# A change to a kernel

A Trainium2 kernel in raw Bass. Each change is traced through the code before it is run; then its result is given, and at the end why.

## The inputs

From the reference program:

~~~python
D_MODEL = 1024
BATCH = 1
SEQ = 512
DEPTH = 1
N_META = 16
POOL_WIDTH = D_MODEL // 2
POOL_WINDOWS = (2, 4, 8, 16)
POOL_GROUP = POOL_WIDTH // len(POOL_WINDOWS)
N_HEADS = 8
HEAD_DIM = 64
ATTN_WIDTH = N_HEADS * HEAD_DIM
Q_BLOCK = 128
RMS_EPS = 1e-6
IN_SIZES = (POOL_WIDTH, POOL_WIDTH, ATTN_WIDTH, ATTN_WIDTH, ATTN_WIDTH, ATTN_WIDTH, N_HEADS, D_MODEL, D_MODEL)
N_IN = 2 * POOL_WIDTH + 4 * ATTN_WIDTH + N_HEADS + 2 * D_MODEL
N_HEADS_2 = D_MODEL // HEAD_DIM
N_SB_HEADS = N_HEADS_2 // 2
N_CA_HEADS = N_HEADS_2 - N_SB_HEADS
D_SB = N_SB_HEADS * HEAD_DIM
D_CA = N_CA_HEADS * HEAD_DIM
D_IN = 3 * D_SB + 3 * D_CA
D_FF = 4 * D_MODEL
CHUNK = 64
LEFT_CHUNKS = 8
BAND = (LEFT_CHUNKS + 1) * CHUNK
REL_CLIP = 128
N_REL = 2 * REL_CLIP + 1
EPS = 1e-6
NEG_INF = -1e30
_drawn_inputs = setup_inputs
def setup_inputs(seed=0):
    out = dict(first_inputs(seed))
    for name, value in second_inputs(seed + 1).items():
        if name != "x":
            out[name + "_2"] = value
    return out
def setup_inputs(seed=0):
    import zlib
    import numpy as np
    out = dict(_drawn_inputs(seed))
    spreads = {}
    factors = {'meta_tokens': 3.465,
     'norm_g': 6.23,
     'final_norm_g': 2.872,
     'g_norm1_2': 8.0,
     'g_q_2': 8.0,
     'g_k_2': 8.0,
     'rel_bias_2': 8.0,
     'g_norm2_2': 8.0,
     'b_ada_2': 3.408}
    for name, (base, spread) in spreads.items():
        noise = np.random.default_rng([zlib.crc32(name.encode()), seed]).standard_normal(out[name].shape)
        drawn = base * np.exp(spread * noise) if base else spread * noise
        out[name] = __import__('jax').numpy.asarray(drawn.astype(out[name].dtype))
    for name, factor in factors.items():
        out[name] = (out[name] * factor).astype(out[name].dtype)
    return out
~~~

## The kernel

This version passes the check below. Parts that the changes do not touch are left out, as marked.

~~~python
from contextlib import ExitStack
import concourse.bass as bass
from concourse import mybir
F32 = mybir.dt.float32
F32R = mybir.dt.float32r
ALU = mybir.AluOpType
ACT = mybir.ActivationFunctionType
AX = mybir.AxisListType
D = 1024
SEQ = 512
META = 16
TOK = META + SEQ
# ... lines 13 to 17 left out
ORDER_1 = (("qk", 0), ("qk", 1), ("uz", 0), ("qk", 2), ("uz", 1), ("qk", 3), ("uz", 2), ("uz", 3))
def plan():
    out = [("rows", "w_in", kh, C_V) for kh in range(2)]
    out += [("cols", "w_in", C_ZA + 256 * j, C_ZA + 256 * j + 128) for j in range(2)]
    for kind, p in ORDER_1:
        a, b = (C_Q, C_K) if kind == "qk" else (C_ZP, C_U)
# ... lines 24 to 27 left out
    for ch in range(2):
        for kh in range(2):
            out.append(("rows", "w_out", kh, 512 * ch))
    out += [("rows", "w_in_2", kh, 2560) for kh in range(2)]
    for p in range(4):
        out.append(("cols", "w_in_2", 1536 + 128 * p, 2048 + 128 * p))
    out += [("rows", "w_in_2", kh, 1024) for kh in range(2)]
    for p in range(4):
        out.append(("cols", "w_in_2", 128 * p, 512 + 128 * p))
    for ch in range(2):
        for kh in (1, 0):
            out.append(("rows", "w_o_2", kh, 512 * ch))
    for q in range(4):
        for j in range(4):
            out.append(("cols", "w1_2", 1024 * q + 256 * j, 1024 * q + 256 * j + 128))
        for ch in range(2):
            for kh in range(2):
                out.append(("rows", "w2_2", 2 * q + kh, 512 * ch))
    return out
FG, CA, SB = range(8), range(8, 16), range(16, 24)
LAST_J = {h: -1 if h in FG else 0 for h in range(24)}
def n_score(h, i):
    return 4 * h + 4 - i
def n_turn(h, j):
    return (5 * h if h in FG else 40 + 4 * (h - 8)) + 4 - j
def pieces_of(heads):
    out = []
    for n, h in enumerate([*heads, None]):
        scores = [] if h is None else [("S", h, i) for i in (3, 2, 1, 0)]
        if n:
            g = heads[n - 1]
            blocks = range(3, LAST_J[g] - 1, -1)
            for j in blocks:
                out.append(("T", g, j))
                if scores:
                    out.append(scores.pop(0))
            out += [("V", g, j) for j in blocks]
        out += scores + ([None] * 4 if n == 0 else [])
    return out
AGE = dict(logits=1, max=2, exp=3, rcp=4, norm=5, sig=1, scan=3, weight=4, ph=1, pl=2, half=1, both=2, oh=3, ol=4,
           gate=3, oh_fg=4, ol_fg=5)
def beats_of(pieces, per_step, ready):
    flat, first = [], []
    for g, n in enumerate(per_step):
        first.append(len(flat))
        for _ in range(n):
            flat.append(pieces.pop(0) if pieces and ready(pieces[0]) <= g else None)
    first.append(len(flat))
    return flat + pieces + [None] * 12, first
def program(nc, x, xcols, wall, wf, poolw, params, fng, wada, crow_in, rel, out):
    units = plan()
    crows = nc.dram_tensor("c_rows", (8, TOK), F32, kind="Internal").ap()
    kept = nc.dram_tensor("x_kept", (4, 128, D), F32, kind="Internal").ap()
    gates = nc.dram_tensor("gate_rows", (2, D), F32, kind="Internal").ap()
    NW = len(units)
    W_V, W_ZA, W_1, W_G = 0, 2, 4, 12
    W_OUT = 24
    W_VCA, W_CA, W_VSB, W_SB, W_O, W_MLP = 28, 30, 34, 36, 40, 44
    over = [("half", 1), ("v", 5), ("za", 2), ("za", 4)] + [("ku", m + 1) for m in range(8)]
    for e_ in range(4):
        over += [("g", 4 * e_ + 2), ("g", 4 * e_ + 4), ("up", 4 * e_ + 4)]
    over += [("half", 2), ("out", 4), ("out", 8), ("out", 8), ("vca", 4), ("vca", 4)]
    over += [("pq", 2 * p + 2) for p in range(4)] + [("half", 3), ("vsb", 4)] + [("pq", 2 * p + 10) for p in range(4)]
# ... lines 91 to 95 left out
    before = {W_OUT + 3: ("up", 16), W_VCA: ("up", 16), W_VCA + 1: over[W_OUT + 1], W_CA: over[W_OUT + 2],
              W_CA + 1: over[W_VCA + 1], W_MLP: ("value", n_turn(23, 0)), W_MLP + 2: over[W_O + 2]}
    for w_ in range(NH, NW):
        before.setdefault(w_, over[w_ - NH])
    with ExitStack() as ctx:
        def sb(name, shape, dt=F32, where=ctx):
            return where.enter_context(nc.sbuf_tensor(name, shape, dt))
        psum = ctx.enter_context(nc.psum_tensor("psum", [128, 8, 512], F32))
        bank = [psum[:, i, :] for i in range(8)]
# ... lines 105 to 174 left out
        qk = sb("qk", [128, 2, 2, SEQ], where=b2a)
# ... lines 176 to 195 left out
        def sems(of, *names):
            return {n: ctx.enter_context(nc.semaphore(of + n)) for n in names}
# ... lines 198 to 202 left out
        a = sems("act_", "wh", "sq0", "hh0", "rb", "hn", "wfh", "v", "f", "crow", "za", "qh", "kh", "z", "u", "zs", "yh", "g", "mh",
                 "n1", "xk", "hh1", "vca", "sq", "ln", "sq_s", "vsb", "n3", "hh2", "r", "sh",
                 "exp", "norm", "sig", "sig1", "turn", "o", "oh")
        v = sems("dve_", "wl", "acc", "ss0", "dg", "xn0", "hl0", "hn", "wfl", "v", "f", "scan", "crow", "cc", "za", "u", "y", "yz", "yl", "m",
                 "ml", "tile", "mod", "ada", "x1", "yk", "xn1", "t1", "hl1", "vca", "q", "qn", "ql", "kl", "vsb", "x2", "xn2", "t2", "hl2",
# ... lines 208 to 219 left out
        f_qk = {p: m for m, (kind, p) in enumerate(ORDER_1) if kind == "qk"}
        beats_f, first_f = beats_of(pieces_of(FG), [0] * 16 + [1] * 112 + [1, 2] * 16,
                                    lambda x: 0 if x is None else 16 * (f_qk[x[1] // 2] + 1) + 7)
        steps_s = 188
        beats_s, first_s = beats_of(
            pieces_of(CA) + pieces_of(SB), [1, 1, 1, 1, 2] * 22 + [1, 1] + [1, 2] * 24 + [2] * 7 + [4] * 5 + [1] * 16,
            lambda x: 0 if x is None else 16 * (x[1] // 2 - 4) + 33 if x[1] in CA else 16 * (x[1] // 2 - 8 + 7) + 9 - 2 * (x[1] > 21))
# ... lines 227 to 263 left out
        def scores_at(h, i):
            m, n = META if h in FG else 0, 128 * (i + 1)
            if m + n > 512:
                return psum[:, 4:6, :].rearrange("p a b -> p (a b)")[:, 512 - (m + n) // 2:512 + (m + n) // 2]
# ... lines 268 to 273 left out
        def ends(x):
            return x is not None and x[0] == "V" and x[2] == LAST_J[x[1]]
# ... lines 276 to 326 left out
        VCA_BANK, TURN_BANK = (0, 1, 2, 6), ((4, 5), (7, 3))
        block = ctx.enter_context(nc.Block())
        @block.sync
        def _(e):
            todo = [1]
            def loads_to(last):
                while todo[0] <= min(last, len(units) - 1):
                    n = todo[0]
                    todo[0] += 1
                    if n >= NR:
                        e.wait_ge(v["wl"], 4 * (n - NR) + 4)
                    e.dma_start(raw[:, n % NR, :], wall[n]).then_inc(d[f"w{n % NR}"], 16)
            for kt in range(8):
                e.dma_start(xt[:, kt, :], xcols[kt]).then_inc(d[f"x{kt}"], 16)
            loads_to(5)
            e.wait_ge(v["scan"], 1)
            e.dma_start(crows, fc[0:8, :]).then_inc(d["c"], 16)
            e.wait_ge(d["c"], 16)
            def row_of_c(h):
                if h > 1:
                    e.wait_ge(v["score"], n_score(h - 2, 0))
# ... lines 348 to 359 stand in the diff
            row_of_c(1)
            loads_to(7)
            for m in range(10):
                for b_ in range(first_f[16 * m], first_f[16 * m + 16]):
                    x_ = beats_f[b_]
# ... lines 365 to 372 stand in the diff
                e.dma_start(x1[:, i, :], x[128 * i:128 * i + 128, :]).then_inc(d[f"x{i}"], 16)
            e.dma_start(gf[:, :], fng.to_broadcast([128, D])).then_inc(d["gf"], 16)
            loads_to(W_OUT + 3 + NR)
            for i in range(4):
                e.wait_ge(a["xk"], i + 1)
                e.dma_start(kept[i], x1[:, i, :]).then_inc(d[f"x{4 + i}"], 16)
            def table(h):
                if h > 9:
                    e.wait_ge(v["score"], n_score(h - 2, 0))
                e.dma_start(bt[h % 2], rel[h - 8]).then_inc(d[f"bt{h % 2}"], 16)
            e.wait_ge(v["m"], 24)
            table(8)
            table(9)
            loads_to(W_CA + NR)
            for m in range(10):
                if 1 <= m < 5:
                    twice(3 + m)
                for b_ in range(first_s[16 * m], first_s[16 * m + 16]):
                    x_ = beats_s[b_]
                    if x_ and x_[0] == "S" and x_[2] == 0 and x_[1] + 2 in CA:
                        table(x_[1] + 2)
                loads_to(W_CA + m + 1 + NR)
                if m >= 6:
                    twice(2 + m)
# ... lines 397 to 403 left out
        def _(e):
            def upper(w, c):
# ... lines 406 to 413 left out
                e.activation(home(w)[0][:, 512 * c:512 * c + 512], raw_of(w, c), ACT.Copy).then_inc(a["wh"], 1)
            def slot(w, s_):
                for c in upper_at(w, s_):
                    upper(w + 1, c)
            def first_unit(c, n, done):
                part = slice(512 * c, 512 * (c + n))
                e.dma_start(raw[:, 0, part], wall[0][:, part]).then_inc(d[done], 16)
            def h_raw(kt):
# ... lines 422 to 424 left out
                e.activation(hh[:, kt, 0:TOK], xt[:, kt, :], ACT.Copy, scale=c_ng[:, kt:kt + 1]).then_inc(a["hh0"], 1)
# ... lines 426 to 429 left out
            def h_first(kt):
# ... lines 431 to 435 left out
                e.activation(hh[:, kt, 0:TOK], xt[:, kt, :], ACT.Copy, scale=c_ng[:, kt:kt + 1]).then_inc(a["hn"], 1)
            def values(i):
# ... lines 438 to 441 left out
                e.activation(v2[0:r, i, :, 0:64], bank[i if i < 4 else 7][0:r, :].rearrange("p (h c) -> p h c", h=8),
                             ACT.Copy, scale=sm[0:r, 48 + i:49 + i]).then_inc(a["v"], 1)
# ... lines 444 to 448 left out
            upper(0, 0)
            h_raw(0)
            upper(0, 1)
# ... lines 452 to 454 left out
            upper(0, 2)
            h_raw(2)
            squares_0(2)
            upper(0, 3)
# ... lines 459 to 462 left out
            for kt in range(4, 8):
                h_raw(kt)
                squares_0(kt)
                upper(1, kt - 4)
            e.wait_ge(d["wf"], 16)
            e.activation(wfh[:, :, :], wfb[:, :, :], ACT.Copy).then_inc(a["wfh"], 1)
# ... lines 469 to 471 left out
            for c in range(4):
                upper(2, c)
            values(3)
            e.wait_ge(t["rb"], 1)
            e.activation(rs[:, :], psum[:, 5:7, :].rearrange("p a b -> p (a b)")[:, 496:1024],
                         ACT.Copy).then_inc(a["rb"], 1)
# ... lines 478 to 484 left out
            for j in range(2):
                for s_ in range(8):
                    slot(W_ZA + j, s_)
                    if j == 1 and s_ == 6:
                        for kt in range(4):
                            h_first(kt)
                    if s_ % 4 == 3 and not (j == 1 and s_ == 7):
                        n = 2 * j + s_ // 4
                        e.wait_ge(v["za"], 2 * n + 1)
                        e.activation(tmp[:, n % 2, :], za[:, n, :], ACT.Sigmoid).then_inc(a["za"], 1)
            for kt in range(4, 8):
                h_first(kt)
            e.wait_ge(v["za"], 7)
            e.activation(tmp[:, 1, :], za[:, 3, :], ACT.Sigmoid).then_inc(a["za"], 1)
            def queries(p, src, scale, parts=(0, 1)):
                upper = stacks(p)
                if p > 1 and 0 in parts:
                    e.wait_ge(t["score"], 8 * p - 8)
                for i in parts:
                    e.activation(upper[i][64 * i:64 * i + 64, :], src[64 * i:64 * i + 64, :], ACT.Copy,
                                 scale=scale).then_inc(a["qh"], 1)
# ... lines 506 to 515 stand in the diff
                e.activation(block_p(h, i), block_p(h, i), ACT.Exp, bias=nmx, accum_out=su).then_inc(a["exp"], 1)
            def normalize(h, i):
                mx, su, nmx = small(h, i)
                e.wait_ge(v["rcp"], n_score(h, i))
                e.activation(block_p(h, i), block_p(h, i), ACT.Copy, scale=mx).then_inc(a["norm"], 1)
            def sigmoids(h, i):
                n = 128 * (i + 1)
                gg = gb[n_score(h, i) % 2]
                e.wait_ge(t["score"], n_score(h, i))
                e.wait_ge(t["turn"], n_turn(h - 2, 0))
                e.activation(block_p(h, i), scores_at(h, i), ACT.Sigmoid).then_inc(a["sig"], 1)
                if n_sb(h, i) > 2:
                    e.wait_ge(v["pw"], n_sb(h, i) - 2)
                else:
                    e.wait_ge(v["m"], 24)
                e.activation(gg[:, 512 - n:512], scores_at(h, i), ACT.Sigmoid, scale=-1.0).then_inc(a["sig1"], 1)
            def turned(h, j):
                _, ph, _, _, _ = head(h)
                rows, w_ = (128 if j >= 0 else META), 512 - 128 * max(j, 0)
                bk, _ = turn_bank[n_turn(h, j)]
                e.wait_ge(t["turn"], n_turn(h, j))
                if h == 8:
# ... lines 538 to 540 left out
                e.activation(ph[0:rows, PT[j]:PT[j] + w_], bank[bk][0:rows, 0:w_], ACT.Copy).then_inc(a["turn"], 1)
            def half_out(h):
# ... lines 543 to 545 left out
                e.activation(tmp[0:64, 0, :], out_bank(h)[64:128, :], ACT.Copy).then_inc(a["o"], 1)
            def out_upper(h):
# ... lines 548 to 553 left out
                e.activation(ah[:, y, :], tmp[:, 1, :], ACT.Copy).then_inc(a["oh"], 1)
# ... lines 555 to 559 left out
                if ends(x_ := at(AGE["oh_fg"])) and x_[1] in FG and x_[1] % 2:
                    out_upper(x_[1])
                if ends(x_ := at(AGE["oh"])) and x_[1] not in FG and x_[1] % 2:
                    out_upper(x_[1])
                if (x_ := at(AGE["exp"])) and x_[0] == "S" and x_[1] not in SB:
                    exp(*x_[1:])
                if (x_ := at(AGE["sig"])) and x_[0] == "S" and x_[1] in SB:
                    sigmoids(*x_[1:])
                if (x_ := at(AGE["ph"])) and x_[0] == "T":
                    turned(*x_[1:])
                if ends(x_ := at(AGE["half"])):
                    half_out(x_[1])
            def pool_gate(p, part):
                if part == 0:
                    e.wait_ge(v["y"], p + 1)
                    e.activation(z_raw[p], z_raw[p], ACT.Sigmoid).then_inc(a["zs"], 1)
                else:
                    e.wait_ge(v["yz"], p + 1)
                    e.wait_ge(t["score"], n_score(7, 0))
                    e.activation(ah[:, p, :], y_raw[p], ACT.Copy).then_inc(a["yh"], 1)
            for n in range(steps_f):
# ... lines 581 to 586 stand in the diff
                    if n == (129, 132, 135, 139)[p]:
                        pool_gate(p, 0)
                    if n == (131, 134, 137, 141)[p]:
                        pool_gate(p, 1)
                if w < W_G and k == 7:
                    kind, p = ORDER_1[n // 16]
                    e.wait_ge(t["qz"], n // 16 + 1)
                    if kind == "qk":
                        queries(p, bank[0], 0.125)
                    else:
                        if p == 0:
                            e.wait_ge(d["c"], 16)
                            e.wait_ge(t["tpc"], 1)
                        e.activation(z_raw[p], bank[0], ACT.Copy).then_inc(a["z"], 1)
                elif w < W_G and k == 15:
# ... lines 602 to 608 stand in the diff
                        e.activation(ub.rearrange("p (a b) -> p a b", a=2), psum[:, 1:3, 0:264],
                                     ACT.Copy).then_inc(a["u"], 1)
                elif k % 8 == 7:
                    i = (n - 128) // 8
                    e.wait_ge(t["g"], i + 1)
                    e.wait_ge(v["yz"], i + 1)
                    e.activation(sg[:, i, :], bank[i % 3], ACT.Sigmoid).then_inc(a["g"], 1)
            for b_ in range(first_f[steps_f], end_f):
                beat(beats_f, b_)
            e.wait_ge(d["crow"], 16)
            e.activation(products, crow, ACT.Sigmoid).then_inc(a["crow"], 1)
            for ee in range(4):
                for dd in range(2):
                    w = W_G + 3 * ee + dd
                    if ee == 0:
                        continue
                    for s_ in range(8):
                        slot(w, s_)
                        if s_ % 4 == 3:
                            i = 4 * ee + 2 * dd + s_ // 4
                            e.wait_ge(t["g"], i + 1)
# ... lines 630 to 633 left out
                for s_ in range(8):
                    slot(w, s_)
                    if s_ % 4 == 3:
# ... lines 637 to 641 left out
                        e.activation(mh[:, n, :], two[:, 0, :], ACT.Copy).then_inc(a["mh"], 1)
            for s_ in range(8):
                slot(W_OUT, s_)
            for c in range(4):
                upper(W_OUT + 2, c)
            for c in range(4):
                upper(W_OUT + 3, c)
# ... lines 649 to 657 left out
            def keep(i):
                e.wait_ge(g["rs1"], 3 * i + 3)
                e.activation(x1[:, i, :], scaled[:, i % 2, :], ACT.Copy, scale=sm[:, 128 + 2 * i:129 + 2 * i]).then_inc(a["xk"], 1)
            def h_upper(i, b):
# ... lines 662 to 664 left out
                e.activation(hh[:, 4 * b:4 * b + 4, META + 128 * i:META + 128 * i + 128],
                             two[:, b, :].rearrange("p (k c) -> p k c", k=4), ACT.Copy).then_inc(a["hh1"], 1)
            def vca(i):
                e.wait_ge(t["vca"], i + 1)
                e.activation(v_ca[:, i, :, 0:64], bank[VCA_BANK[i]].rearrange("p (h c) -> p h c", h=8),
                             ACT.Copy).then_inc(a["vca"], 1)
            for c in range(4):
                upper(W_VCA, c)
            upper(W_VCA + 1, 0)
            upper(W_VCA + 1, 1)
# ... lines 675 to 677 left out
            upper(W_VCA + 1, 2)
# ... lines 679 to 685 left out
            upper(W_VCA + 1, 3)
# ... lines 687 to 692 left out
            upper(W_CA, 0)
# ... lines 694 to 696 left out
            upper(W_CA, 1)
# ... lines 698 to 700 left out
            upper(W_CA, 2)
            vca(2)
            upper(W_CA, 3)
# ... lines 704 to 708 left out
            for n in range(steps_s):
# ... lines 710 to 719 left out
                if 16 <= n < 80 and k in (6, 8, 10, 12):
                    p, part = 3 + n // 16, (k // 2 - 3) % 2
                    if k < 10:
# ... lines 723 to 726 left out
                        queries(p, qk[:, p % 2, 0, :], 1.0, (part,))
                    else:
                        e.wait_ge(v["qn"], 2 * p - 6)
                        keys(p, qk[:, p % 2, 1, :], (part,))
# ... lines 731 to 740 left out
                elif n in VSB_OUT:
                    i = VSB_OUT.index(n)
                    e.wait_ge(t["vsb"], i + 1)
                    if i == 0:
                        e.wait_ge(v["kl"], 16)
                    e.activation(v_sb[:, i, :, 0:64], bank[VSB_BANK[i]].rearrange("p (h c) -> p h c", h=8),
                                 ACT.Copy).then_inc(a["vsb"], 1)
                if 96 <= n < 176 and n - 96 in SB_UPPER:
                    for p, sub, part in SB_UPPER[n - 96]:
                        e.wait_ge(t["pq"], 8 + 2 * p + sub + 1)
                        if sub:
                            keys(8 + p, bank[0], (part,))
# ... lines 753 to 764 left out
            def h_upper_2(i, b):
                e.wait_ge(v["t2"], 2 * i + b + 1)
                e.activation(hh[:, 4 * b:4 * b + 4, META + 128 * i:META + 128 * i + 128],
                             two[:, b, :].rearrange("p (k c) -> p k c", k=4), ACT.Copy).then_inc(a["hh2"], 1)
            slot(W_O + 1, 6)
            slot(W_O + 1, 7)
            for c in range(4):
                upper(W_O + 3, c)
# ... lines 773 to 775 left out
            upper(W_MLP, 0)
            upper(W_MLP, 1)
# ... lines 778 to 780 left out
            upper(W_MLP, 2)
            upper(W_MLP, 3)
# ... lines 783 to 788 left out
            upper(W_MLP + 1, 0)
            upper(W_MLP + 1, 1)
            h_upper_2(3, 0)
            h_upper_2(3, 1)
            upper(W_MLP + 1, 2)
            upper(W_MLP + 1, 3)
# ... lines 795 to 801 left out
            def relu_hi(n):
# ... lines 803 to 805 left out
                e.activation(ah[:, n % 8, :], s2[n % 2], ACT.Copy).then_inc(a["sh"], 1)
# ... lines 807 to 832 left out
        def _(e):
            def lower(w, c):
                e.wait_ge(a["wh"], 4 * w + c + 1)
                cs = slice(512 * c, 512 * c + 512)
                e.tensor_tensor(home(w)[1][:, cs], raw_of(w, c), home(w)[0][:, cs].bitcast(F32),
                                ALU.subtract).then_inc(v["wl"], 1)
            def sum_up(m):
                src, loaded, n = tile_of(m)
# ... lines 841 to 844 left out
                e.tensor_tensor_reduce(out=products, in0=src, in1=crow, scale=1.0, scalar=0.0, op0=ALU.mult,
# ... lines 846 to 946 left out
                        gate(2 * j + s_ // 4)
                        silu(2 * j + s_ // 4)
                if j == 0:
                    e.wait_ge(t["tpc"], 1)
                    e.tensor_copy(ccol[:, :, :],
                                  bank[5].rearrange("p (i c) -> p i c", i=4)[:, :, 0:8]).then_inc(v["cc"], 1)
            for kt in range(4, 8):
                h_lower_first(kt)
            gate(3)
            silu(3)
            def queries(p, src, scale, parts=(0, 1)):
                both = stacks(p)
                for i in parts:
                    rows, other = slice(64 * i, 64 * i + 64), slice(64 - 64 * i, 128 - 64 * i)
                    e.wait_ge(a["qh"], 2 * p + i + 1)
                    e.scalar_tensor_tensor(both[i][other, :], src[rows, :], scale, both[i][rows, :].bitcast(F32),
                                           ALU.mult, ALU.subtract).then_inc(v["ql"], 1)
            def keys(p, src, parts=(0, 1)):
                _, _, *both = stacks(p)
                for i in parts:
                    rows = slice(64 * i, 64 * i + 64)
# ... lines 968 to 974 stand in the diff
                mx, _, _ = small(h, i)
                e.wait_ge(t["score"], n_score(h, i))
                if h in FG:
                    if i == 3:
                        e.wait_ge(d[f"cb{h % 2}"], 16 * (h // 2 + 1))
                        if h > 1:
                            e.wait_ge(t["turn"], n_turn(h - 2, -1))
                        elif h == 0:
                            e.wait_ge(v["cc"], 1)
                            e.wait_ge(t["f"], 2)
                    e.scalar_tensor_tensor(block_p(h, i), scores_at(h, i), ccol[:, i, h:h + 1],
                                           cb[:, h % 2, 0:META + n], ALU.add, ALU.subtract).then_inc(v["score"], 1)
                else:
                    if i == 3:
                        e.wait_ge(g["bt"], h - 7)
                        if h > 9:
                            e.wait_ge(t["turn"], n_turn(h - 2, 0))
                    e.tensor_tensor_reduce(out=block_p(h, i), in0=scores_at(h, i), in1=bt[h % 2][:, 512 - n:512],
                                           scale=1.0, scalar=-3.0e38, op0=ALU.add, op1=ALU.max,
                                           accum_out=mx).then_inc(v["score"], 1)
            def maximum(h, i):
# ... lines 996 to 1019 left out
            def turned(h, j):
                _, ph, pl, _, _ = head(h)
                rows, w_ = (128 if j >= 0 else META), 512 - 128 * max(j, 0)
# ... lines 1023 to 1025 left out
                e.tensor_tensor(pl[0:rows, o:o + w_], bank[bk][0:rows, 0:w_], ph[0:rows, o:o + w_].bitcast(F32),
                                ALU.subtract).then_inc(v["turn"], 1)
            def both_out(h):
                par = 64 * (h % 2)
                e.wait_ge(a["o"], h + 1)
                if h > 1 and not par:
                    e.wait_ge(v["ol"], h // 2)
                e.tensor_tensor(tmp[par:par + 64, 1, :], out_bank(h)[0:64, :], tmp[0:64, 0, :],
# ... lines 1034 to 1065 left out
            def pool_sums(p, s_):
# ... lines 1067 to 1074 left out
                src = us[(s_ + 1) % 2] if s_ else ub
                if s_ <= p:
                    e.tensor_tensor(us[s_ % 2][:, lo:TOK], src[:, lo:TOK], src[:, lo - dd:TOK - dd],
                                    ALU.add).then_inc(v["u"], 1)
                else:
                    e.scalar_tensor_tensor(us[(p + 1) % 2][:, META:TOK], us[p % 2][:, META:TOK], 1.0 / (2 << p),
                                           ub[:, META:TOK], ALU.mult, ALU.subtract).then_inc(v["u"], 1)
            def pool_out(p):
                e.wait_ge(t["y"], p + 1)
                e.scalar_tensor_tensor(y_raw[p], bank[2 if p == 3 else 0], c_ps[:, p:p + 1], z_raw[p], ALU.mult,
                                       ALU.mult).then_inc(v["y"], 1)
            def pool_gate(p, part):
                if part == 0:
                    e.wait_ge(a["zs"], p + 1)
                    e.tensor_tensor(y_raw[p], y_raw[p], z_raw[p], ALU.mult).then_inc(v["yz"], 1)
                else:
                    e.wait_ge(a["yh"], p + 1)
                    e.tensor_tensor(al[:, p, :], y_raw[p], ah[:, p, :].bitcast(F32), ALU.subtract).then_inc(v["yl"], 1)
            for n in range(steps_f):
                w, k = W_1 + n // 16, n % 16
                if k % 2:
# ... lines 1096 to 1103 stand in the diff
                    p = ORDER_1[n // 16 - 1][1]
                    if k <= p + 1:
                        pool_sums(p, k)
                    if k == (9 if p == 3 else 13):
                        pool_out(p)
                for p in range(4):
                    if n == (130, 133, 136, 140)[p]:
                        pool_gate(p, 0)
                    if n == (132, 135, 138, 142)[p]:
                        pool_gate(p, 1)
            for b_ in range(first_f[steps_f], end_f):
                beat(beats_f, b_)
            e.wait_ge(a["crow"], 1)
            e.tensor_tensor(crow, crow, products, ALU.mult).then_inc(v["crow"], 1)
            def merge(ee, i):
                n = 2 * ee + i // 2
                e.wait_ge(t["up"], 4 * ee + i + 1)
                e.wait_ge(a["g"], 4 * ee + i + 1)
                if i % 2 == 0:
                    if n:
                        e.wait_ge(a["mh"], n)
# ... lines 1125 to 1188 left out
            def h_lower(i, b):
                e.wait_ge(a["hh1"], 2 * i + b + 1)
                part = (slice(None), slice(4 * b, 4 * b + 4), slice(META + 128 * i, META + 128 * i + 128))
# ... lines 1192 to 1239 left out
            for n in range(steps_s):
# ... lines 1241 to 1243 left out
                if 16 <= n < 80 and k in (5, 6):
                    p, sub = n // 16 - 1, k - 5
                    e.wait_ge(a["sq_s"], p + 1)
                    e.wait_ge(v["q"], 2 * p + sub + 1)
                    e.tensor_tensor(qk[:, p % 2, sub, :], qk[:, p % 2, sub, :], sq[:, sub, :],
                                    ALU.mult).then_inc(v["qn"], 1)
                if 16 <= n < 80 and k in (7, 9, 11, 13):
                    p, part = 3 + n // 16, (k // 2 - 3) % 2
                    if k < 10:
                        queries(p, qk[:, p % 2, 0, :], 1.0, (part,))
                    else:
                        keys(p, qk[:, p % 2, 1, :], (part,))
                for p, sub, part in SB_LOWER.get(n - 96, ()):
                    if sub:
                        keys(8 + p, bank[0], (part,))
                    else:
                        queries(8 + p, bank[1], 0.125, (part,))
                for b_ in range(first_s[n], first_s[n + 1]):
                    beat(beats_s, b_)
                if n < 64 and k % 8 == 7:
                    p, sub = n // 16, k // 8
                    e.wait_ge(a["sq"], 2 * p + sub + 1)
                    if sub == 0 and p == 0:
# ... lines 1267 to 1273 stand in the diff
                elif n in VSB_OUT:
                    i = VSB_OUT.index(n)
                    e.wait_ge(a["vsb"], i + 1)
                    e.tensor_tensor(v_sb[:, i, :, 64:128], bank[VSB_BANK[i]].rearrange("p (h c) -> p h c", h=8),
                                    v_sb[:, i, :, 0:64].bitcast(F32), ALU.subtract).then_inc(v["vsb"], 1)
            for b_ in range(first_s[steps_s], end_s):
                beat(beats_s, b_)
            def add_gated(j, bk, ready, n, ch, i, sem):
                o = x2[:, i, 512 * ch:512 * ch + 512]
                dst = tmp[:, n % 2, :]
                e.wait_ge(ready, n + 1)
                if n == 0 and j == 0:
                    e.wait_ge(d["gt0"], 16)
                    e.wait_ge(v["ol"], 12)
                elif n == 0:
                    e.wait_ge(d["gt1"], 16)
                if n >= 2:
                    e.wait_ge(sem, 2 * n - 2)
                if j == 0 and ch == 0:
                    e.wait_ge(d[f"x{i}"], 48)
                e.tensor_tensor(dst, bank[bk], gt[:, j, 512 * ch:512 * ch + 512], ALU.mult).then_inc(sem, 1)
                e.wait_ge(sem, 2 * n + 1)
                e.tensor_tensor(o, o, dst, ALU.add).then_inc(sem, 1)
# ... lines 1297 to 1315 left out
            def h_lower_2(i, b):
                e.wait_ge(a["hh2"], 2 * i + b + 1)
                part = (slice(None), slice(4 * b, 4 * b + 4), slice(META + 128 * i, META + 128 * i + 128))
# ... lines 1319 to 1397 left out
        def _(e):
# ... lines 1399 to 1447 left out
            def load_tile(m):
                if m in range(4, 40) or m > 43:
                    e.wait_ge(v["tile"], m - 3)
                dst, loaded, _ = tile_of(m)
                e.dma_start(dst, wada[m]).then_inc(loaded, 16)
# ... lines 1453 to 1489 left out
        def _(e):
# ... lines 1491 to 1494 left out
            def by_cols(w, sub, k, out_, c0, n, start, stop, fresh):
                o = 256 * k + 128 * sub
                upper, lower = home(w)
                if fresh and k % 2 == 0:
                    e.wait_ge(v["wl"], 4 * w + k // 2 + 1)
                return three(out_, upper[:, o:o + 128], lower[:, o:o + 128], hh[:, k, c0:c0 + n],
                             hl[:, k, c0:c0 + n], start, stop)
            def by_rows(w, k, kt, out_, lhs, c0, rows, start, stop):
                o = slice(512 * k, 512 * k + 512)
                upper, lower = home(w)
                return three(out_, lhs[0][:, kt, c0:c0 + rows], lhs[1][:, kt, c0:c0 + rows], upper[:, o],
# ... lines 1506 to 1508 left out
            for k in range(4):
                e.wait_ge(v["wl"], k + 1)
                e.wait_ge(v["hl0"], k + 1)
                for c0, rows, bk in cuts:
                    ins = by_rows(0, k, k, bk, (hh, hl), c0, rows, k == 0, False)
            ins.then_inc(t["half"], 1)
            for i, (c0, rows, bk) in enumerate(cuts):
                for k in range(4):
# ... lines 1517 to 1519 left out
                    ins = by_rows(1, k, 4 + k, bk, (hh, hl), c0, rows, False, k == 3)
                ins.then_inc(t["v"], 1)
                if i == 1:
                    e.wait_ge(v["acc"], 7)
                    for j, (c1, rows1, _) in enumerate(cuts):
# ... lines 1525 to 1527 left out
                if i == 3:
                    e.wait_ge(v["dg"], 5)
                    flat = psum[:, 5:7, :].rearrange("p a b -> p (a b)")
# ... lines 1531 to 1540 left out
                                hl[:, k, c0:c0 + n], k == 0, k == 7)
                    if k == 7:
                        ins.then_inc(t["f"], 1)
            for j in range(2):
                for sub in range(2):
                    n = 2 * j + sub
                    if n < 2:
                        e.wait_ge(v["v"], n + 1)
                    else:
                        e.wait_ge(v["za"], 2 * n - 3)
                    for k in range(8):
                        ins = by_cols(W_ZA + j, sub, k, bank[n % 2], META, SEQ, k == 0, k == 7, sub == 0)
                        if n == 3 and k == 3:
                            ins.then_inc(t["zh"], 1)
                    ins.then_inc(t["za"], 1)
                if j == 0:
                    e.wait_ge(v["scan"], 1)
                    for i in range(4):
                        ins = e.transpose(bank[5][:, 128 * i:128 * i + 128],
                                          fc[:, META + 128 * i:META + 128 * i + 128], ident[:, :])
                    ins.then_inc(t["tpc"], 1)
            def score(h, i):
# ... lines 1563 to 1571 stand in the diff
                    if c > 1:
                        e.wait_ge(v["score"], c - 1 if i > 1 else c - 2)
                elif h in CA:
                    if c > 34:
                        e.wait_ge(v["score"], c - 2)
                    else:
                        e.wait_ge(v["t1"], 8)
                elif c > 66:
                    e.wait_ge(a["sig1"], c - 66)
                else:
                    e.wait_ge(v["score"], c - 2)
                q, k_up, k_lo, dst = stacks(p)[odd], stacks(p)[2 + odd], stacks(p)[4 + odd], scores_at(h, i)
# ... lines 1584 to 1592 stand in the diff
                i0, n = max(j, 0), n_turn(h, j)
                bk, prev = turn_bank[n]
                m = META if h in FG else 0
                if h in SB:
                    e.wait_ge(v["pw"], n_sb(h, i0))
                else:
                    e.wait_ge(a["norm"], n_score(h, i0))
                if prev:
                    e.wait_ge(v["turn"], prev)
                elif bk == 3:
                    e.wait_ge(v["v"], 4)
                if h == 8 and j == 3:
                    e.wait_ge(v["vca"], 4)
                for i in range(i0, 4):
                    o = off(h, i) + (m + 128 * j if j >= 0 else 0)
                    ins = e.transpose(bank[bk][:, 128 * (i - i0):128 * (i - i0) + 128], head(h)[0][:, o:o + 128],
                                      ident[:, :])
                ins.then_inc(t["turn"], 1)
            def value(h, j):
                _, ph, pl, vals, _ = head(h)
                i0, rows, w_ = max(j, 0), (128 if j >= 0 else META), 512 - 128 * max(j, 0)
                lhs = vals[0:rows, j if j >= 0 else 4, :]
# ... lines 1615 to 1626 left out
                e.matmul(out_bank(h)[:, 128 * i0:512], lhs, ph[0:rows, PT[j]:PT[j] + w_], start=(j == 3), stop=False,
                         skip_group_check=True)
                e.matmul(out_bank(h)[:, 128 * i0:512], lhs, pl[0:rows, PT[j]:PT[j] + w_], start=False,
                         stop=(j == LAST_J[h]), skip_group_check=True).then_inc(t["value"], 1)
            def beat(x_):
                if x_ is None:
# ... lines 1633 to 1635 left out
            def product(p):
# ... lines 1637 to 1641 left out
                else:
                    m = [kind for kind in ORDER_1].index(("uz", p)) + 1
                    e.wait_ge(*((a["z"], ORDER_1[m][1] + 1) if ORDER_1[m][0] == "uz" else (v["ql"], 2 * ORDER_1[m][1] + 2)))
                e.matmul(bank[2 if p == 3 else 0], pw[:, 128 * p:128 * p + 128], us[(p + 1) % 2][:, META:TOK],
                         start=True, stop=True).then_inc(t["y"], 1)
            for m in range(8):
                w = W_1 + m
                for k in range(16):
                    n = 16 * m + k
                    if k == 0:
                        if m == 0:
                            e.wait_ge(v["za"], 5)
                            e.wait_ge(v["hn"], 1)
                        elif ORDER_1[m - 1][0] == "uz":
                            e.wait_ge(a["z"], ORDER_1[m - 1][1] + 1)
                        else:
                            e.wait_ge(v["ql"], 2 * ORDER_1[m - 1][1] + 2)
                        if m > 1 and ORDER_1[m - 2][0] == "uz":
                            e.wait_ge(v["y"], ORDER_1[m - 2][1] + 1)
                    if k == 8:
                        if m == 0:
                            e.wait_ge(v["za"], 7)
                            e.wait_ge(v["v"], 5)
# ... lines 1665 to 1670 stand in the diff
                    if k < 8:
                        ins = by_cols(w, 0, k, bank[0], META, SEQ, k == 0, k == 7, True)
                        if k == 7:
                            ins.then_inc(t["qz"], 1)
                    else:
                        for j in range(2):
                            ins = by_cols(w, 1, k - 8, bank[1 + j][:, 0:264], 264 * j, 264, k == 8, k == 15, False)
                        if k == 15:
                            ins.then_inc(t["ku"], 1)
                    if m and ORDER_1[m - 1][0] == "uz" and k == 11:
                        product(ORDER_1[m - 1][1])
                    for b_ in range(first_f[n], first_f[n + 1]):
                        beat(beats_f[b_])
            for i in range(4):
                w = W_G + i // 2
                for k in range(8):
                    n = 128 + 8 * i + k
                    if k == 0:
                        if i == 0:
                            e.wait_ge(a["z"], 4)
                            e.wait_ge(v["y"], 3)
# ... lines 1692 to 1730 left out
            for kh in range(2):
                w = W_OUT + kh
                for i in range(4):
                    if kh == 0 and i == 0:
                        e.wait_ge(v["m"], 22)
                    if kh == 0 and i == 3:
                        e.wait_ge(v["turn"], n_turn(7, -1))
                    for k in range(4):
                        if i == 0:
                            e.wait_ge(v["wl"], 4 * w + k + 1)
                            e.wait_ge(v["ml"], 4 * kh + k + 1)
                        ins = by_rows(w, k, 4 * kh + k, bank[OUT_BANK[0][i]], (mh, ml), 128 * i, 128,
                                      kh == 0 and k == 0, kh == 1 and k == 3)
                    if kh:
                        ins.then_inc(t["out"], 1)
                if kh == 0:
# ... lines 1747 to 1787 left out
            for n in range(steps_s):
# ... lines 1789 to 1812 left out
                elif n < 160:
                    p, sub = (n - 96) // 16, k // 8
                    if k % 8 == 0:
                        if p:
                            e.wait_ge(v["kl"] if sub else v["ql"], 16 + 2 * p)
# ... lines 1818 to 1822 left out
                else:
                    i, kt = o_step(n)
                    w = W_O + (kt < 4)
                    if kt == 4:
                        e.wait_ge(*((v["ql"], 24), (v["kl"], 24), (a["sig1"], 32), (a["sig1"], 32))[i])
# ... lines 1828 to 1857 left out
            def o_block(i):
                if i == 1:
                    e.wait_ge(v["turn"], n_turn(23, 0))
                for n, kt in enumerate((4, 5, 6, 7, 0, 1, 2, 3)):
# ... lines 1862 to 1891 left out
            for q in range(4):
# ... lines 1893 to 1903 left out
                for m in range(4):
                    w, ch, kh = W_MLP + 8 * q + 4 + m, m // 2, m % 2
                    for i in range(4):
                        for k in range(4):
                            if i == 0:
                                e.wait_ge(v["wl"], 4 * w + k + 1)
                                if ch == 0:
                                    e.wait_ge(v["sl"], 8 * q + 4 * kh + k + 1)
                            ins = by_rows(w, k, 4 * kh + k, bank[i + (0 if ch else 4)], (ah, al), 128 * i, 128,
                                          kh == 0 and k == 0, kh == 1 and k == 3)
                        if kh:
                            ins.then_inc(t["w2"], 1)
                    if kh == 0:
                        ins.then_inc(t["half"], 1)
def kernel(x, meta_tokens, norm_g, w_in, b_forget, pool_w, pool_scale, w_up_pool, w_up_attn, w_out, final_norm_g,
# ... lines 1919 to 1926 left out
    def packed(unit):
# ... lines 1928 to 1932 left out
        if kind == "rows":
# ... lines 1934 to 1964 left out
~~~

## The check

Each version is built for the chip and then run in the instruction-level simulator with its race detector on. The run must end, and the outputs must be finite and agree with the reference within bounds. A version can fail by a data race, a semaphore race, a deadlock, NaN or inf, wrong values, a read of memory that it has not written, or a refusal by the build. The simulator fills memory that was never written with NaN and refuses most reads of bytes that still belong to an earlier tile. The race detector takes semaphore waits and drains, with what follows from them, as order. Queue order serves between TensorE's matmuls and transposes, except in the row-tile case below; on another engine it does not order a compute instruction's write after an earlier compute instruction's read, whatever the distance. It also counts as data races, when nothing orders them, two engines on one PSUM bank and 32-partition quadrant, reads included; two matmuls from different row tiles of one tiling mode into one bank and quadrant; and two Pool instructions in which different Q7 cores both read or both write the same 16 partitions, the cores being counted from each operand's start partition. A wait on an engine's compute instruction covers its earlier compute instructions. Most reads of SBUF or PSUM bytes last written under another tensor's name are refused, padding included.

## Change 1, to the kernel above

~~~diff
--- before.py
+++ after.py
@@ -348,12 +348,9 @@
                 e.dma_start(cb[:, h % 2, :], crows[h:h + 1, :].to_broadcast([128, TOK])).then_inc(d[f"cb{h % 2}"], 16)
             def twice(p):
                 _, _, *keys = stacks(p)
-                for i, k in enumerate(keys):
-                    if i < 2:
-                        e.wait_ge(a["kh"], 2 * p + i + 1)
-                    else:
-                        e.wait_ge(v["kl"], 2 * p + i - 1)
-                    par = 64 * (i % 2)
+                for i, k in enumerate(keys[0:2]):
+                    e.wait_ge(a["kh"], 8 + 2 * p + i + 1)
+                    par = 64 * i
                     e.dma_start(k[64 - par:128 - par, :].bitcast(F32),
                                 k[par:par + 64, :].bitcast(F32)).then_inc(d[f"kd{p % 2}"], 16)
             row_of_c(0)
@@ -365,8 +362,6 @@
                     if x_ and x_[0] == "S" and x_[2] == 0 and x_[1] + 2 in FG:
                         row_of_c(x_[1] + 2)
                 loads_to(W_1 + m + 1 + NR)
-                if m < 8 and ORDER_1[m][0] == "qk":
-                    twice(ORDER_1[m][1])
             e.wait_ge(v["ol"], 4)
             e.wait_ge(t["value"], n_turn(7, -1))
             for i in range(4):
@@ -506,10 +501,12 @@
             def keys(p, src, parts=(0, 1)):
                 _, _, *upper = stacks(p)
                 for i in parts:
-                    dst = upper[i][64 * i:64 * i + 64, :]
-                    if p < 4:
-                        dst = dst.rearrange("p (a b) -> p a b", a=2)
-                    e.activation(dst, src[64 * i:64 * i + 64], ACT.Copy).then_inc(a["kh"], 1)
+                    rows, other = slice(64 * i, 64 * i + 64), slice(64 - 64 * i, 128 - 64 * i)
+                    for r in (rows, other) if p < 4 else (rows,):
+                        dst = upper[i][r, :]
+                        if p < 4:
+                            dst = dst.rearrange("p (a b) -> p a b", a=2)
+                        e.activation(dst, src[rows], ACT.Copy).then_inc(a["kh"], 1)
             def exp(h, i):
                 mx, su, nmx = small(h, i)
                 e.wait_ge(v["max"], n_score(h, i))
@@ -581,6 +578,8 @@
                 w, k = W_1 + n // 16, n % 16
                 if k % 2:
                     slot(w, k // 2)
+                if k == 1 and 16 <= n < 144 and ORDER_1[n // 16 - 1][0] == "qk":
+                    keys(ORDER_1[n // 16 - 1][1], psum[:, 1:3, 0:264], (1,))
                 for b_ in range(first_f[n], first_f[n + 1]):
                     beat(beats_f, b_)
                 for p in range(4):
@@ -602,7 +601,7 @@
                     kind, p = ORDER_1[n // 16]
                     e.wait_ge(t["ku"], n // 16 + 1)
                     if kind == "qk":
-                        keys(p, psum[:, 1:3, 0:264])
+                        keys(p, psum[:, 1:3, 0:264], (0,))
                     else:
                         if p:
                             e.wait_ge(v["u"], p * (p + 3) // 2)
@@ -968,7 +967,7 @@
                     dst, upper_ = both[2 + i][rows, :], both[i][rows, :].bitcast(F32)
                     if p < 4:
                         dst, upper_ = (x_.rearrange("p (a b) -> p a b", a=2) for x_ in (dst, upper_))
-                    e.wait_ge(a["kh"], 2 * p + i + 1)
+                    e.wait_ge(a["kh"], 4 * p + 2 * i + 1 if p < 4 else 8 + 2 * p + i + 1)
                     e.tensor_tensor(dst, src[rows], upper_, ALU.subtract).then_inc(v["kl"], 1)
             def logits(h, i):
                 n = 128 * (i + 1)
@@ -1096,8 +1095,8 @@
                     slot(w, k // 2)
                 if k == 9 and n < 128 and ORDER_1[n // 16][0] == "qk":
                     queries(ORDER_1[n // 16][1], bank[0], 0.125)
-                if k == 1 and 16 <= n < 144 and ORDER_1[n // 16 - 1][0] == "qk":
-                    keys(ORDER_1[n // 16 - 1][1], psum[:, 1:3, 0:264])
+                if k in (1, 3) and 16 <= n < 144 and ORDER_1[n // 16 - 1][0] == "qk":
+                    keys(ORDER_1[n // 16 - 1][1], psum[:, 1:3, 0:264], (k // 2,))
                 for b_ in range(first_f[n], first_f[n + 1]):
                     beat(beats_f, b_)
                 if n >= 16 and n // 16 <= 8 and ORDER_1[n // 16 - 1][0] == "uz":
@@ -1267,7 +1266,7 @@
                         for j in range(4):
                             e.wait_ge(d[f"x{4 + j}"], 32)
                     if sub == 0 and p > 1:
-                        e.wait_ge(a["kh"], 2 * p + 6)
+                        e.wait_ge(a["kh"], 2 * p + 14)
                         e.wait_ge(v["kl"], 2 * p + 6)
                     e.tensor_scalar(qk[:, p % 2, sub, :], bank[sub], c_gqk[:, sub:sub + 1], (0.125, 1.0)[sub],
                                     ALU.mult, ALU.mult).then_inc(v["q"], 1)
@@ -1563,9 +1562,12 @@
                 p, odd = h // 2, h % 2
                 m, n, c = (META if h in FG else 0), 128 * (i + 1), n_score(h, i)
                 if i == 3:
-                    e.wait_ge(v["ql"], 2 * p + 2)
-                    e.wait_ge(v["kl"], 2 * p + 2)
-                    e.wait_ge(d[f"kd{p % 2}"], 64 * (p // 2) + 64)
+                    e.wait_ge(v["ql"], 2 * p + 1 + odd)
+                    e.wait_ge(v["kl"], 2 * p + 1 + odd)
+                    if p < 4:
+                        e.wait_ge(a["kh"], 4 * p + 2 + 2 * odd)
+                    else:
+                        e.wait_ge(d[f"kd{p % 2}"], 32 * (p // 2) - 32)
                 if h in FG:
                     if h == 0 and i == 3:
                         e.wait_ge(v["cc"], 1)
@@ -1584,9 +1586,9 @@
                 parts = 2 if m + n > 512 else 1
                 size = (m + n) // parts
                 for j in range(parts):
-                    for k in (k_up, k_lo):
-                        ins = e.matmul(dst[:, size * j:size * j + size], q[:, 128 * i:128 * i + 128],
-                                       k[:, size * j:size * j + size], start=k is k_up, stop=k is k_lo,
+                    for k, rows in ((k_up, slice(0, 128)), (k_lo, slice(64 * odd, 64 * odd + 64))):
+                        ins = e.matmul(dst[:, size * j:size * j + size], q[rows, 128 * i:128 * i + 128],
+                                       k[rows, size * j:size * j + size], start=k is k_up, stop=k is k_lo,
                                        skip_group_check=True)
                 ins.then_inc(t["score"], 1)
             def turn(h, j):
@@ -1665,6 +1667,7 @@
                         elif ORDER_1[m - 1][0] == "uz":
                             e.wait_ge(a["u"], ORDER_1[m - 1][1] + 1)
                         else:
+                            e.wait_ge(a["kh"], 4 * ORDER_1[m - 1][1] + 4)
                             e.wait_ge(v["kl"], 2 * ORDER_1[m - 1][1] + 2)
                     if m == 0 and 0 < k < 8:
                         e.wait_ge(v["hn"], k + 1)
~~~

### Trace

**Step 1. The hunks.**
- H1, sync `twice(p)`: copies only `keys[0:2]` (upper stacks), waits `a["kh"] >= 8+2p+i+1`, two DMAs of 16 on `kd{p%2}`; the `v["kl"]` wait and the lower copies go.
- H2, sync: `twice` is no longer called for p = 0..3.
- H3, ACT `keys`: for p < 4 two copies per part, into `rows` and `other` of `upper[i]`; `a["kh"]` gains 2 per part.
- H4, H5, ACT: part 0 stays at k == 15; part 1 moves to k == 1 of the next unit; both read `psum[:, 1:3, 0:264]`.
- H6, DVE `keys`: new wait value on `a["kh"]`.
- H7, DVE: part 0 at k == 1, part 1 at k == 3.
- H8, DVE: `a["kh"]` wait 2p+6 becomes 2p+14.
- H9, PE `score`: waits on `ql`, `kl`, `kh`, `kd` recounted.
- H10, PE: the `k_lo` matmul contracts 64 rows.
- H11, PE: added wait `a["kh"] >= 4p+4` at k == 8.

**Step 2. Values of `a["kh"]`.** For p < 4, part i increments to 4p+2i+1 (`rows`) and 4p+2i+2 (`other`). Part 0 of p precedes part 1, which precedes p+1, so p = 0 gives 1,2 | 3,4 and p = 3 gives 13,14 | 15,16. For p ≥ 4 each part adds one: p = 4 gives 17, 18, which equals 8+2p+i+1; p = 11 gives 31, 32. H1 and H6 match. H8 guards `qk[:, p%2]`, last read by stack 4+(p−2) = p+2, whose second key count is 8+2(p+2)+2 = 2p+14. H9 waits 2 for h = 0, 4 for h = 1, 16 for h = 7: the `other` copy of that head. H11 waits 4, 8, 12, 16. Every constant is reachable and names the intended instruction.

**Step 3. Values of `kd`.** `twice` now runs for p = 4..7 (m = 1..4) and p = 8..11 (m = 6..9), 32 each. `kd0`: 32, 64, 96, 128 for p = 4, 6, 8, 10. The wait `32 * (p // 2) - 32` gives 32, 64, 96, 128; for p = 5, 7, 9, 11 on `kd1` likewise. Can DMAs of p+2 fill the count for p? `twice(p+2)` waits `kh` of p+2, behind ACT `queries(p+2)` with `t["score"] >= 8(p+2) - 8`, the last score of pair p, issued after the `kd` wait. The count is unambiguous.

**Step 4. Removed waits.** With H2 the sync queue loses its `kh` and `kl` waits for p < 4. The following instructions carry their own: `row_of_c` waits `v["score"]`, `loads_to` waits `v["wl"]`, the `x1` loads wait `v["ol"]` 4 and `t["value"]`. The last wait follows all FG scores, which waited `kh` and `kl`. Nothing printed leaned on the lost waits.

**Step 5. Written bytes.** `k_up` is read on 128 rows: ACT writes both halves for p < 4; for p ≥ 4 ACT writes `rows` and the DMA writes the other half. `k_lo` is read on `64*odd..64*odd+64`, exactly the `rows` DVE writes into `both[2 + i]` for i = odd. `q` rows `64*odd` hold the upper query. PE now waits `ql >= 2p+1+odd`, DVE's write of `both[odd][other]`, itself behind `a["qh"] >= 2p+odd+1`. The dropped term is q_lo·k_lo, a product of two residuals, small against the remaining three. No unwritten read appears.

**Step 6. The `other` copy.** ACT reads PSUM partitions 0–63 and writes SBUF partitions 64–127. The Trainium skill, "SBUF — State Buffer", says each operand has its own start address and the instruction one channel count; both starts are multiples of 64 and the count is 64 on both. The destination is the same tile and dtype as the `rows` copy. Overwriting the stack of p−2 is covered by the `t["score"]` wait in ACT `queries(p)`, earlier on that queue.

**Step 7. ACT against DVE on banks 1 and 2, first trip (p = 0).** The Trainium skill, "PSUM — Partial Sum Buffer", states that a ScalarE read and a VectorE read of one bank and quadrant collide, even as two reads.
- ACT, n = 15, after `t["ku"] >= 1`: instruction A1 reads `src[0:64]` (banks 1, 2, quadrants 0 and 1), `kh` = 1. Instruction A2 reads the same `src[rows]` for `r = other`, `kh` = 2.
- DVE, n = 17: `keys(0, ..., (0,))` waits `a["kh"] >= 4*0 + 0 + 1 = 1`, then `tensor_tensor(dst, src[rows], upper_, ...)` reads banks 1, 2, quadrants 0 and 1.

Is A2 ordered with that DVE read? The wait for 1 covers A1 and earlier, not A2. An earlier DVE wait could cover it: at n = 17 the line before is `slot(w, 0)`, whose lowers wait on `a["wh"]` for unit w+1. The body of DVE `slot` is left out. ACT's `slot(w, 0)` at n = 17 comes after A2 in its queue, so if DVE's slot 0 holds a `lower` whose `upper` ACT issues at n = 17, A2 is covered. `upper_at` is left out; part 0 stays undecided.

**Step 8. Part 1, same trip.** ACT, n = 17: `slot(w, 0)`, then A3 (`kh` = 3) and A4 (`kh` = 4), both reading partitions 64–127 of banks 1, 2. DVE, n = 19: `slot(w, 1)`, then waits `kh >= 3` and reads the same quadrants 2 and 3. A4 is not covered by 3. Cover could come only from DVE's `slot(w, 1)` waiting for an `upper` issued by ACT at n = 19, or from a beat; for p = 0 the first score is ready at 16·1+7 = 23, so no beat exists at n = 17..19. The schedule has 8 slots for 4 chunks per unit, so at most half the slots carry a chunk if each holds one. Safety at p = 0 needs slot 0 and slot 1 both to carry a same-slot wait, in adjacent slots. The move of DVE part 1 to k == 3 allows that reading, but no printed line gives it. In the version that passes, the DVE wait `2p+i+1` named the only ACT read of those quadrants; the new wait names the first of two.

**Step 9. Reverse order and later trips.** ACT does not wait `v["kl"]` before A2 or A4, so no order runs the other way. For p = 1 (n = 31, 33, 35) the waits are 5 and 7 against second reads 6 and 8; for p = 3 (unit m = 5, n = 95, 97, 99), 13 and 15 against 14 and 16. There beats may add waits on `a["exp"]` or `a["turn"]` that cover by chance; for p = 0 none do. DVE part 0 (quadrants 0, 1) beside A3, A4 (quadrants 2, 3) is allowed.

**Step 10. PE refill of banks 1, 2.** At k == 8 PE waits `kh >= 4p+4` and `kl >= 2p+2`, covering all readers. ACT part 1 at n = 17 needs no later PE event beyond its slot, so no cycle shows.

**Step 11. The 64-row matmul.** `k_up` uses 128 rows, `k_lo` 64 rows at start 0 or 64, both operands starting alike. Within one score the two are of different tiling modes. Heads h and h+1 use different 64-row tiles into shared score banks, but PE waits `v["score"]` (c−1 or c−2) or `a["sig1"]` before reusing a bank; the bank choice for short rows is left out. Both groups open with `start` on `k_up`, and the two halves at columns 512−size and 512 lie in banks 4 and 5 separately.

**Step 12. Weighing.** Counts, written bytes and values hold. The printed lines leave one pair open: ACT's second copy of each part and DVE's subtract read the same PSUM banks and quadrants, and the DVE wait stops one increment short. Only left-out `slot` waits could close it, and they would have to do so at two adjacent slots. The forecast is a data race, a PSUM bank conflict on banks 1 and 2 at p = 0.

Verdict before the run: it fails with a data race (chance of passing: 42 in 100).

### Result

The version failed with a data race.

~~~text
PsumBankConflict: PSUM bank conflict (core 0): DVE READ(psum) and the earlier Activation READ(psum) both use PSUM bank 1, partitions 0-31, and nothing orders them: the earlier instruction is Activation instruction #72 and engine DVE is only synchronized with Activation instructions through #71.
Prior Instruction I-425 : ACT Activation out=[dt.float32r@k_sb_set+168960:[[2640, 64], [1, 528]]] in=[dt.float32@psum_set+512:[[4096, 64], [512, 2], [1, 264]], 0, 1, 0] func=ActivationFunctionType.Copy  update:S[act_kh]++1
Current Instruction I-2395 : DVE TensorTensor wait:S[act_kh]>=1 out=[dt.float32r@k_sb_set+1056:[[2640, 64], [1, 528]]] in=[dt.float32@psum_set+512:[[4096, 64], [512, 2], [1, 264]], dt.float32@k_sb_set:[[2640, 64], [1, 528]]] op=AluOpType.subtract  update:S[dve_kl]++1
~~~

## Trying a fix

Steps 7 to 9 found this. Activation #72, output offset 168960 = 64 * 2640, is A2; `act_kh` >= 1 reaches only A1, #71. Each `p < 4` part must wait for its second copy, `4 * p + 2 * i + 2`, before DVE reads.

~~~diff
--- before.py
+++ after.py
@@ -968,5 +968,5 @@
                     if p < 4:
                         dst, upper_ = (x_.rearrange("p (a b) -> p a b", a=2) for x_ in (dst, upper_))
-                    e.wait_ge(a["kh"], 4 * p + 2 * i + 1 if p < 4 else 8 + 2 * p + i + 1)
+                    e.wait_ge(a["kh"], 4 * p + 2 * i + 2 if p < 4 else 8 + 2 * p + i + 1)
                     e.tensor_tensor(dst, src[rows], upper_, ALU.subtract).then_inc(v["kl"], 1)
             def logits(h, i):
~~~

The waits become 2 and 4 for p = 0 and 14 and 16 for p = 3, so both ACT reads of a part precede the DVE subtract. ACT issues them without waiting for that subtract, so no cycle appears. The remaining risk is a fault the first one hid, chiefly 64-row tiles of neighbouring heads sharing a score bank, or a slot wait in left-out lines. The printed score waits make either unlikely. Chance of passing: 86 in 100.

The patched version passed the check.

The patched version passed in the simulator and was not run on a chip. The pass confirms that waits of 2 and 4 for p = 0, up to 14 and 16 for p = 3, order both ACT copies before DVE's subtract without a deadlock. It cures the fault and gives up only the overlap of the subtract with the second copy. The try's last reason was too wide: the printed score waits bear only on the score banks, while the slot waits stand in left-out lines, and only the pass speaks for them. No other hunk was tested alone.

## Why change 1 failed

The Trainium skill, "PSUM — Partial Sum Buffer", states the deciding rule: two engines on one bank and quadrant at once collide, reads included. Before the change, `2 * p + i + 1` named the only ACT read of those partitions, so the wait for the data also kept the engines apart. By that page a chip is harmed too when the two reads overlap: error 1004 and mostly wrong read data (not run).

The trace in hindsight. Step 7 found the pair of the message, though it left part 0 undecided. Steps 7 and 8 rested on the left-out `upper_at` and DVE `slot`; step 8's "if each holds one" was a guess. The result settles step 7's doubt: no `a["wh"]` wait covered A2. Step 8's pair, wait 3 against second read 4, was not reached in the failing run; the repaired wait covers it. The doubts of steps 5, 6 and 11 are settled for the simulator by the patched version, which keeps those lines.

To carry over. When a change makes one engine read a PSUM region twice, recheck every other engine that touches the same bank and quadrant: its access must be ordered against each of those reads, by its own wait or by what follows from another, and not only against the one that produces the data it consumes.
